# A change to a kernel

A Trainium2 kernel in raw Bass. Each change is traced through the code before it is run; then its result is given, and at the end why.

## The inputs

From the reference program:

~~~python
D_MODEL = 1024
BATCH = 1
SEQ = 1024
DEPTH = 2
DEC_BATCH = 8
DEC_SEQ = 8
PAST_LEN = 4096
PAGE_SIZE = 128
N_MIXERS = 2
N_ATT_LAYERS = (DEPTH + 1) // 2
N_SG_LAYERS = DEPTH // 2
HEAD_DIM = 128
N_HEADS = D_MODEL // HEAD_DIM
N_KV_HEADS = 2
GROUP = N_HEADS // N_KV_HEADS
IDX_HEADS = 4
IDX_DIM = 64
IDX_SCALE = (IDX_DIM ** -0.5) * (IDX_HEADS ** -0.5)
TOPK_MAX = 256
Q_BLOCK = 64
CHUNK = 128
SG_WIDTH = D_MODEL
SG_GROUPS = 8
SG_GROUP_DIM = SG_WIDTH // SG_GROUPS
D_FF = -(-8 * D_MODEL // (3 * 256)) * 256
ATT_SIZES = (N_HEADS * HEAD_DIM, N_KV_HEADS * HEAD_DIM, N_KV_HEADS * HEAD_DIM,
             IDX_HEADS * IDX_DIM, IDX_DIM, IDX_HEADS)
ATT_IN = sum(ATT_SIZES)
ATT_SPLITS = tuple(int(c) for c in np.cumsum(ATT_SIZES)[:-1])
EPS = 1e-6
kernel_name = "dsa_gmlp_hybrid_decode_step"
_drawn_inputs = setup_inputs
def setup_inputs(seed: int = 0) -> dict:
    key = jax.random.key(seed)
    ks = jax.random.split(key, 24)
    n_pages = PAST_LEN // PAGE_SIZE
    n_used = DEC_BATCH * n_pages
    n_pool = n_used + n_used // 4
    f32 = jnp.float32
    def nrm(k, shape, scale=1.0):
        return jax.random.normal(k, shape, f32) * scale
    perm = jax.random.permutation(ks[0], n_pool)
    page_table = perm[:n_used].reshape(DEC_BATCH, n_pages).astype(jnp.int32)
    return {
        "x_prompt": nrm(ks[1], (BATCH, SEQ, D_MODEL)),
        "x_sample": nrm(ks[2], (DEC_BATCH, DEC_SEQ, D_MODEL)),
        "cache_k": nrm(ks[3], (N_ATT_LAYERS, n_pool, PAGE_SIZE, N_KV_HEADS, HEAD_DIM)),
        "cache_v": nrm(ks[4], (N_ATT_LAYERS, n_pool, PAGE_SIZE, N_KV_HEADS, HEAD_DIM)),
        "cache_kidx": nrm(ks[5], (N_ATT_LAYERS, n_pool, PAGE_SIZE, IDX_DIM)),
        "page_table": page_table,
        "norm_mix": 1.0 + nrm(ks[6], (DEPTH, D_MODEL), 0.02),
        "norm_ffn": 1.0 + nrm(ks[7], (DEPTH, D_MODEL), 0.02),
        "att_w_in": nrm(ks[8], (N_ATT_LAYERS, D_MODEL, ATT_IN), D_MODEL ** -0.5),
        "att_q_norm": 1.0 + nrm(ks[9], (N_ATT_LAYERS, HEAD_DIM), 0.02),
        "att_k_norm": 1.0 + nrm(ks[10], (N_ATT_LAYERS, HEAD_DIM), 0.02),
        "att_w_out": nrm(ks[11], (N_ATT_LAYERS, N_HEADS * HEAD_DIM, D_MODEL), (N_HEADS * HEAD_DIM) ** -0.5),
        "sg_w_in": nrm(ks[12], (N_SG_LAYERS, D_MODEL, 2 * SG_WIDTH), D_MODEL ** -0.5),
        "sg_v_norm": 1.0 + nrm(ks[13], (N_SG_LAYERS, SG_WIDTH), 0.02),
        "sg_w_s": nrm(ks[14], (N_SG_LAYERS, SG_GROUPS, CHUNK, CHUNK), CHUNK ** -0.5),
        "sg_b_s": 1.0 + nrm(ks[15], (N_SG_LAYERS, SG_GROUPS, CHUNK), 0.1),
        "sg_w_out": nrm(ks[16], (N_SG_LAYERS, SG_WIDTH, D_MODEL), SG_WIDTH ** -0.5),
        "ffn_w_gu": nrm(ks[17], (DEPTH, D_MODEL, 2 * D_FF), D_MODEL ** -0.5),
        "ffn_w_down": nrm(ks[18], (DEPTH, D_FF, D_MODEL), D_FF ** -0.5),
    }
def setup_inputs(seed=0):
    import zlib
    import numpy as np
    out = dict(_drawn_inputs(seed))
    spreads = {}
    factors = {'norm_ffn': 2.799, 'att_q_norm': 8.0, 'sg_v_norm': 7.514, 'sg_b_s': 3.913}
    for name, (base, spread) in spreads.items():
        noise = np.random.default_rng([zlib.crc32(name.encode()), seed]).standard_normal(out[name].shape)
        drawn = base * np.exp(spread * noise) if base else spread * noise
        out[name] = __import__('jax').numpy.asarray(drawn.astype(out[name].dtype))
    for name, factor in factors.items():
        out[name] = (out[name] * factor).astype(out[name].dtype)
    return out
~~~

## The kernel

This version passes the check below. Parts that the changes do not touch are left out, as marked.

~~~python
from contextlib import ExitStack
import numpy as np
import concourse.bass as bass
from concourse import mybir
F32 = mybir.dt.float32
F32R = mybir.dt.float32r
BF16 = mybir.dt.bfloat16
I32 = mybir.dt.int32
ALU = mybir.AluOpType
ACT = mybir.ActivationFunctionType
AX = mybir.AxisListType
P = 128
D = 1024
KT = D // P
# ... lines 15 to 17 left out
TOK = SEQ + NS
# ... lines 19 to 33 left out
NC3 = len(CHUNKS)
NTT = SEQ // P + 1
QT, KTILE, VTILE, QITILE, KITILE = 0, 8, 10, 12, 14
NPROJ = 12
KIW = ID + IH
IDX_TILES = 3
SP_TILES = tuple(range(TOPK // P, SEQ // P))
SP_OFF = {i: sum((j + 1) * P for j in SP_TILES if j < i) for i in SP_TILES}
# ... lines 42 to 47 left out
LATE = 2
# ... lines 49 to 52 left out
class Scope:
# ... lines 54 to 62 left out
    def sb(self, name, shape, dtype=F32, side="left"):
        return self.ctx.enter_context(self.nc.sbuf_tensor(f"{self.name}_{name}", shape, dtype, side=side))
    def over(self, name, shape, dtype, offset):
        return self.nc.alloc_sbuf_tensor_at(f"{self.name}_{name}", shape, dtype, offset=offset)
    def ps(self, name, shape, dtype=F32):
        return self.ctx.enter_context(self.nc.psum_tensor(f"{self.name}_{name}", shape, dtype))
    def sem(self, name):
        s = self.ctx.enter_context(self.nc.semaphore(f"{self.name}_{name}"))
        self.sems.append(s)
        return s
# ... lines 73 to 81 left out
    def at(self, S, name, shape, dtype, slot, more=0):
        return S.over(name, shape, dtype, self.base + slot * self.SLOT + more)
# ... lines 84 to 90 left out
class Rstd:
    def __init__(self, S, sums, columns, width, name="", like=None, out=None):
        self.sums, self.width = sums, width
        if like is None:
            self.mean, self.root, self.y, self.a, self.r = (S.sb(name + n, [P, columns]) for n in
                                                            ("mean", "root", "rinv", "newton", "rstd"))
        else:
            self.mean, self.root, self.y, self.a = (v[:, out[1]] for v in (like.mean, like.root, like.y, like.a))
            self.r = out[0][:, out[1]]
        self.root_ready, self.link = S.sem(name + "root_ready"), S.sem(name + "rstd_link")
        self.READY = 6
    def scalar(self, nc, act):
        act.wait_ge(self.link, 1)
        nc.scalar.activation(self.root[:, :], self.mean[:, :], ACT.Sqrt).then_inc(self.root_ready, 1)
    def vector(self, nc, dve):
        self.begin(nc, dve)
        self.rest(nc, dve)
    def begin(self, nc, dve):
        nc.vector.tensor_scalar(self.mean[:, :], self.sums, 1.0 / self.width, EPS, ALU.mult, ALU.add).then_inc(self.link, 1)
    def rest(self, nc, dve):
        dve.wait_ge(self.root_ready, 1)
        nc.vector.reciprocal(self.y[:, :], self.root[:, :]).then_inc(self.link, 1)
        dve.wait_ge(self.link, 2)
        nc.vector.tensor_tensor(self.a[:, :], self.y[:, :], self.y[:, :], ALU.mult).then_inc(self.link, 1)
        dve.wait_ge(self.link, 3)
        nc.vector.tensor_tensor(self.a[:, :], self.a[:, :], self.mean[:, :], ALU.mult).then_inc(self.link, 1)
        dve.wait_ge(self.link, 4)
        nc.vector.tensor_scalar(self.a[:, :], self.a[:, :], -0.5, 1.5, ALU.mult, ALU.add).then_inc(self.link, 1)
        dve.wait_ge(self.link, 5)
        nc.vector.tensor_tensor(self.r[:, :], self.a[:, :], self.y[:, :], ALU.mult).then_inc(self.link, 1)
def column_sums(nc, out, squares, ones):
    for t in range(NTT):
# ... lines 123 to 128 stand in the diff
        last = nc.tensor.matmul(out[:, t * P:(t + 1) * P - skip], columns[:, t:t + 1].to_broadcast([P, P]),
                                ident[:, skip:P], start=True, stop=True)
    return last
def squares(norm, nc, act):
    for k in range(KT):
        if k >= 2:
            act.wait_ge(norm.sq_added, max(1, k - 2))
        nc.scalar.activation(norm.sq[k % 2], norm.x(k), ACT.Square).then_inc(norm.sq_ready, 1)
def add_squares(norm, nc, dve):
    dve.wait_ge(norm.sq_ready, 2)
    nc.vector.tensor_tensor(norm.acc, norm.sq[0], norm.sq[1], ALU.add).then_inc(norm.sq_added, 1)
    for k in range(2, KT):
        dve.wait_ge(norm.sq_ready, k + 1)
        dve.wait_ge(norm.sq_added, k - 1)
        nc.vector.tensor_tensor(norm.acc, norm.acc, norm.sq[k % 2], ALU.add).then_inc(norm.sq_added, 1)
class LateNorm:
    PIECES = ((0, 4, 0), (4, 8, 1), (8, NTT, 0))
    def __init__(self, S, x, gain, width, g, tmp, hi, lo, rows=None):
        self.x, self.gain, self.g, self.hi, self.lo = x, gain, g, hi, lo
        self.sq, self.acc = [tmp[:, 0, :], tmp[:, 1, :]], tmp[:, 2, :]
        self.rows = S.sb("rstd_rows", [P, TOK]) if rows is None else rows
        self.spread, self.sums = S.ps("spread", [P, 512]), S.ps("sums", [P, 512])
# ... lines 151 to 165 left out
        for i, (t0, t1, bank) in enumerate(self.PIECES):
# ... lines 167 to 174 left out
        for i, (t0, t1, bank) in enumerate(self.PIECES):
# ... lines 176 to 192 left out
    def __init__(self, T, W, name, tile, primed=True, ahead=2, columns=P):
        self.W, self.tile, self.primed, self.ahead, self.columns = W, tile, primed, ahead, columns
# ... lines 195 to 206 left out
def first_tile(nc, pe, W, banks, x_parts, x_ready, products, columns=P, made=0):
    for k in range(KT):
        if k >= made:
            pe.wait_ge(x_ready, k + 1 - made)
# ... lines 211 to 219 left out
HALF = KH * P
B11, T1, T2, B21, T3, B22, T4 = range(7)
# ... lines 222 to 224 left out
FRESH = (True, True, True, False, True, True, False)
# ... lines 226 to 231 stand in the diff
    def hi(self, i, k):
# ... lines 233 to 235 left out
DOWN = (B11, B21, T2, T3, T1, T4, B22)
# ... lines 237 to 246 left out
def ffn_operands(S, arena, ahead, later=True):
    tiles = {piece: ahead[:, n, :] for n, piece in enumerate(AHEAD)}
    if later:
        rest = arena.at(S, "x_later", [P, 14, TOK], F32R, 0)
        late = [(i, k) for i in (T3, B22, T4) for k in range(KH)] + [(T2, KH - 1), (B21, KH - 1)]
        tiles.update({piece: rest[:, n, :] for n, piece in enumerate(late)})
    return Operands(tiles)
# ... lines 254 to 259 left out
    for at, pieces in GATE_SLOTS.items():
# ... lines 261 to 268 left out
class Ahead:
    def __init__(self, S, xT, order, ahead, ops, gain, sq_acc, sq, saved):
        self.xT, self.order, self.ops, self.gain, self.sq_acc, self.sq, self.saved = xT, order, ops, gain, sq_acc, sq, saved
        self.steps, self.splits, self.takes, made = [], [], [], []
        for o in order:
            before, own = [p for p in made if p in ahead], (B11, o) if o < KH else (B21, o - KH)
            made = [(T1, o)] if o < KH else [(i, o - KH) for i in (T2, T3, T4)]
# ... lines 276 to 280 left out
        self.squared, self.added, self.scaled, self.hi_ready, self.lo_ready, self.made = (
            S.sem(n) for n in ("squared", "sq_added", "scaled", "op_hi", "op_lo", "op_sum"))
# ... lines 283 to 298 left out
    def scalar(self, nc, act, j, ready, count):
        before, own, _ = self.steps[j]
# ... lines 301 to 314 left out
    def take(self, nc, dve, i, k):
        first, second, far = (block_of(self.xT, n, k) for n in (T1, T3, B22))
        if i == T1:
            dve.wait_ge(self.lo_ready, self.split_count(B11, k))
            nc.vector.tensor_tensor(first, second, first, ALU.subtract).then_inc(self.made, 1)
        elif i == T2:
            dve.wait_ge(self.scaled, self.scaled_count(k + KH))
            dve.wait_ge(self.lo_ready, self.split_count(T1, k))
            nc.vector.tensor_tensor(first, far, first, ALU.subtract).then_inc(self.made, 1)
        elif i == T3:
            dve.wait_ge(self.made, self.take_count(T1, k))
            nc.vector.tensor_tensor(second, far, second, ALU.subtract).then_inc(self.made, 1)
        else:
            dve.wait_ge(self.made, self.take_count(T2, k))
            dve.wait_ge(self.lo_ready, self.split_count(B21, k))
            own = block_of(self.xT, T4, k)
            nc.vector.tensor_tensor(own, own, first, ALU.subtract).then_inc(self.made, 1)
    def vector(self, nc, dve, j):
        before, own, made = self.steps[j]
        for piece in before:
            self.low(nc, dve, *piece)
        if j:
            dve.wait_ge(self.squared, j + 1)
            if j >= 2:
                dve.wait_ge(self.added, j - 1)
            nc.vector.tensor_tensor(self.sq_acc, self.sq_acc, self.sq, ALU.add).then_inc(self.added, 1)
        self.low(nc, dve, *own)
        for piece in made:
            self.take(nc, dve, *piece)
# ... lines 344 to 360 stand in the diff
        def _(sp):
            def load(n):
                if n - 2 > 0:
                    sp.wait_ge(w_lo_ready, n - 2)
                weight_tile(sp, n, W.as_tile(n % 2), w_loaded[n % 2])
# ... lines 366 to 369 left out
            if back is not None:
                for n in range(KT):
                    sp.dma_start(xT[:, n, :], back[:, n, :]).then_inc(x_back[n], 16)
            for n in range(KT):
                sp.wait_ge(evacuated, NC3 * (n + 1))
                sp.dma_start(x_saved[:, n, :], xT[:, n, :]).then_inc(saved[n], 16)
# ... lines 376 to 401 left out
        def _(dve):
# ... lines 403 to 406 left out
            def drain(n):
                if back is not None:
                    dve.wait_ge(x_back[n], 16)
# ... lines 410 to 413 left out
            if source is not None:
                for k in range(made, KT):
                    dve.wait_ge(src_hi, k + 1 - made)
# ... lines 417 to 420 left out
            for n in range(2, KT):
                split(n)
                early.vector(nc, dve, n - 2)
                drain(n - 1)
            nxt.low(nc, dve)
# ... lines 426 to 433 stand in the diff
                if n == 0 and source is not None:
                    first_tile(nc, pe, W, banks, x_parts, src_lo, products, made=made)
# ... lines 436 to 438 left out
                for c, (a, w) in enumerate(CHUNKS):
                    if n >= 2:
                        pe.wait_ge(evacuated, NC3 * (n - 2) + c + 1)
                    for k in range(KT):
                        for j, (part, m) in enumerate(W.parts(n % 2)):
                            last = nc.tensor.matmul(banks[NC3 * (n % 2) + c][:, 0:w], part[:, k * P:(k + 1) * P],
# ... lines 445 to 453 stand in the diff
    LAST = FT - 1
# ... lines 455 to 457 left out
    OUTS = len(FOLDED_OUTS)
    SETS = len(sets)
    tiles = tuple(k + h for k in range(KH) for h in (0, KH))
    with Scope(nc, name) as S:
        ops = ffn_operands(S, arena, ahead)
        wh, wl = (arena.at(S, n, [P, 3, HALF], F32R, 14, 12 * HALF * i) for i, n in enumerate(("w_hi_more", "w_lo_more")))
        E, rows, both, g0 = (arena.at(S, n, [P, w], F32, 14, 24 * HALF + more) for n, w, more in (
            ("w_sum", HALF, 0), ("rows", TOK, 4 * HALF), ("t_u2", TOK, 4 * HALF + 4 * TOK), ("gate0", H2, 4 * HALF + 8 * TOK)))
        u4 = arena.at(S, "u4", [P, H2], F32, 34)
        more_sums = arena.at(S, "more_sums", [P, H2 + 2 * P], F32, 34)
# ... lines 468 to 474 stand in the diff
        stage_hi = [xT[:, t, 0:H2].bitcast(F32R) for t in STAGE_TILES + (0,)]
        stage_lo = [xT[:, t, H2:TOK].bitcast(F32R) for t in STAGE_TILES] + [xT[:, 1, 0:H2].bitcast(F32R)]
        acc = S.ps("acc", [P, 8 * 512])
# ... lines 478 to 484 stand in the diff
        xw_hi, xw_lo, t_made = S.sem("xw_hi"), S.sem("xw_lo"), S.sem("t_made")
        last_squared, last_scaled, summed, spread, rows_ready = (
            S.sem(n) for n in ("last_squared", "last_scaled", "summed", "spread", "rows_ready"))
# ... lines 488 to 502 left out
        d_copied, d_added, x_back, back_added = (S.sem(n) for n in ("d_copied", "d_added", "x_back", "back_added"))
# ... lines 504 to 537 left out
        def read_of(z, n):
            if z < OUTS:
                return (d_copied, len(COPIES) * z + COPIES.index(n) + 1) if n in COPIES else (d_added, len(ADDS) * z + ADDS.index(n) + 1)
            return d_added, len(ADDS) * OUTS + PRODUCTS * (z - OUTS) + n + 1
# ... lines 542 to 546 left out
        bank_of = lambda z, n: ((3 if z % 2 else 0), 1, 2)[{0: 0, 2: 0, 4: 0, 6: 0, 1: 1, 3: 2, 5: 2}[n]]
# ... lines 548 to 560 stand in the diff
            def load_set(n):
# ... lines 562 to 565 left out
            def store_act(n):
                sp.wait_ge(act_ready, 2 * n + 2)
                sp.dma_start(a_kept[n, :, 0:H2], a0).then_inc(act_stored, 16)
                sp.dma_start(a_kept[n, :, H2:TOK], a1).then_inc(act_stored, 16)
            def store_last():
                sp.wait_ge(act_ready, 2 * LAST + 2)
                sp.dma_start(a_kept[LAST, :, 0:H2], b21).then_inc(act_stored, 16)
                sp.dma_start(a_kept[LAST, :, H2:TOK], b22).then_inc(act_stored, 16)
            def keep(m, i):
                sp.wait_ge(kept_lo, kept_count(m, i))
                if i == T1:
                    sp.dma_start(o_kept[m, i, :, 0:H2], xT[:, 0, 0:H2]).then_inc(stage_stored[3], 16)
# ... lines 578 to 723 left out
        def _(act):
# ... lines 725 to 730 left out
            def w_high(n, i, source, ready, need, free):
# ... lines 732 to 734 left out
                nc.scalar.activation(w_parts(i)[0], source, ACT.Copy).then_inc(w_hi_ready, 1)
# ... lines 736 to 747 left out
            def high_22(n, free):
                if isinstance(n, int) and n == 0:
                    w_high(n, 6, A22, own.loaded[1], 16, free)
                else:
# ... lines 752 to 758 stand in the diff
                act.wait_ge(ready, n + 1)
# ... lines 760 to 769 left out
            nc.scalar.activation(rows[:, :], xT[:, KT - 1, :], ACT.Square).then_inc(last_squared, 1)
            act.wait_ge(last_squared, 1)
            act.wait_ge(last_saved, 16)
            nc.scalar.activation(xT[:, KT - 1, :], xT[:, KT - 1, :], ACT.Copy, scale=gain[:, KT - 1:KT]).then_inc(last_scaled, 1)
# ... lines 774 to 929 left out
        def _(dve):
# ... lines 931 to 934 left out
            def take(i):
                k = KH - 1
                first, second = block_of(xT, T1, k), block_of(xT, T3, k)
                if i == T2:
                    dve.wait_ge(last_scaled, 1)
                    nc.vector.tensor_tensor(first, block_of(xT, B22, k), first, ALU.subtract).then_inc(t_made, 1)
                elif i == T3:
                    dve.wait_ge(last_scaled, 1)
                    nc.vector.tensor_tensor(second, block_of(xT, B22, k), second, ALU.subtract).then_inc(t_made, 1)
                else:
                    dve.wait_ge(t_made, sum_later(T2, k))
                    dve.wait_ge(xw_lo, split_count(B21, k))
                    own_block = block_of(xT, T4, k)
                    nc.vector.tensor_tensor(own_block, own_block, first, ALU.subtract).then_inc(t_made, 1)
# ... lines 949 to 1070 left out
            sum_1(0)
# ... lines 1072 to 1087 stand in the diff
            R.rest(nc, dve)
            for k in range(KH - 1):
                low(T3, k)
# ... lines 1091 to 1225 left out
            for z in range(SETS):
                more, adds, backs = z + 1 < SETS, z >= OUTS, OUTS <= z < 2 * OUTS
# ... lines 1228 to 1271 left out
            def drain(q):
                o = tiles[q]
                z = SETS - OUTS + FOLDED_OUTS.index(o % KH)
                for n in (6, 1, 5, 4):
                    dve.wait_ge(*read_of(z, n))
# ... lines 1277 to 1286 left out
            if nxt is not None:
                nxt.low(nc, dve)
            if coming is not None:
# ... lines 1290 to 1298 stand in the diff
            FREE_NOW = {3: t_ready, 5: u2_ready, 6: c22_ready}
            def product(n, p, first):
                if not (first and NEEDS[p] == A_1):
# ... lines 1302 to 1307 left out
                for k in range(KH):
                    if first and (p, k) in SPLIT_LATER:
                        pe.wait_ge(xw_lo, split_count(p, k))
                    for c in range(2):
                        for j, (w, x) in enumerate(((w_hi, ops.hi), (w_hi, ops.lo), (w_lo, ops.hi))):
                            last = nc.tensor.matmul(bank(2 * PAIR[p] + c)[:, 0:QC], w[:, k * P:(k + 1) * P],
                                                    x(p, k)[:, c * QC:(c + 1) * QC],
                                                    start=FRESH[p] and k == 0 and j == 0, stop=k == KH - 1 and j == 2,
# ... lines 1316 to 1324 stand in the diff
                if i == 2:
# ... lines 1326 to 1371 left out
            for q in range(len(tiles)):
                pe.wait_ge(d_lo_ready, flat_count(q))
                if q < 2:
                    for n in ((6, 1), (5,))[q]:
                        pe.wait_ge(*read_of(SETS - 2 if n == 6 else SETS - 1, n))
                steps = [(c, k) for c in range(NC3) for k in range(NFLAT)] if q else [(c, k) for k in range(NFLAT) for c in range(NC3)]
                for c, k in steps:
# ... lines 1379 to 1383 left out
                    hi, lo = (ops.tiles[n] for n in FLAT_TILES[k])
                    for j, (part, x) in enumerate(((W.hi, hi), (W.hi, lo), (W.lo, hi))):
                        last = nc.tensor.matmul(bank(NC3 * (q % 2) + c)[:, 0:w], part[:, q % 2, k * P:(k + 1) * P],
                                                x[:, a:a + w],
# ... lines 1388 to 1397 stand in the diff
        tr = [S.ps(f"tr{i}", [P, 512]) for i in range(4)]
        gain_nat, gain_tr = S.sb("gain_nat", [GAINS * KT, P]), S.ps("gain_tr", [P, 512])
# ... lines 1400 to 1405 left out
        rows = lambda n: P if n < TILES else NS
# ... lines 1407 to 1461 left out
def store_stage(nc, xT, y_prompt, y_sample, arena, g):
# ... lines 1463 to 1465 left out
    DEEP, HALF = 4, D // 2
    with Scope(nc, "store") as S:
# ... lines 1468 to 1472 left out
        rows = lambda n: P if n < TILES - 1 else NS
# ... lines 1474 to 1499 left out
        def _(sp):
            for n in range(TILES):
                for h in range(2):
                    sp.wait_ge(copied[h], n + 1)
                    sp.dma_start(dst(n, h), y_nat[0:rows(n), n % DEEP, h * HALF:(h + 1) * HALF]).then_inc(stored[n % DEEP][h], 16)
# ... lines 1505 to 1507 left out
class MixWeights:
    ROW = (0, 64, 96)
    HIGH = P
    def __init__(self, S, arena, ws_nat):
# ... lines 1512 to 1515 left out
        self.ones = arena.at(S, "bias_ones", [self.HIGH, P], BF16, 16, 6 * KT * P + 4 * KT * NS)
        self.ws_loaded, self.bias_loaded, self.small_loaded = S.sem("ws_loaded"), S.sem("bias_loaded"), S.sem("small_loaded")
# ... lines 1518 to 1524 stand in the diff
    wi = w_in.rearrange("(k p) (n c) -> n p k c", p=P, c=P)
    column = lambda n: n if n < KH else n + KH
    SPLIT_LATER = later_than(GATE_AHEAD)
    with Scope(nc, "sgin") as S:
        ops = gate_operands(S, arena, x_low)
        rows, both = arena.at(S, "rows", [P, TOK], F32, 12), arena.at(S, "t_u2", [P, TOK], F32, 13)
        wh, wl = (arena.at(S, n, [P, 3, HALF], F32R, 30, 12 * HALF * i) for i, n in enumerate(("w_hi_more", "w_lo_more")))
        E, v_acc, v_sq = (arena.at(S, n, [P, w], F32, 30, 24 * HALF + more) for n, w, more in (
# ... lines 1533 to 1544 stand in the diff
        slot = lambda part, more, i: part[:, i // 2, HALF * (i % 2):HALF * (i % 2 + 1)] if i < 4 else more[:, i - 4, :]
        w_parts = lambda i: (slot(W.hi, wh, i), slot(W.lo, wl, i))
        xw_hi, xw_lo, t_made = S.sem("xw_hi"), S.sem("xw_lo"), S.sem("t_made")
        last_squared, last_scaled, summed, spread, rows_ready = (
            S.sem(n) for n in ("last_squared", "last_scaled", "summed", "spread", "rows_ready"))
# ... lines 1550 to 1792 left out
        def _(dve):
# ... lines 1794 to 1797 left out
            def take(i):
                k = KH - 1
                first, second = block_of(xT, T1, k), block_of(xT, T3, k)
                if i == T2:
                    dve.wait_ge(last_scaled, 1)
                    nc.vector.tensor_tensor(first, block_of(xT, B22, k), first, ALU.subtract).then_inc(t_made, 1)
                elif i == T3:
                    dve.wait_ge(last_scaled, 1)
                    nc.vector.tensor_tensor(second, block_of(xT, B22, k), second, ALU.subtract).then_inc(t_made, 1)
                else:
                    dve.wait_ge(t_made, sum_later(T2, k))
                    dve.wait_ge(xw_lo, split_count(B21, k))
                    own_block = block_of(xT, T4, k)
                    nc.vector.tensor_tensor(own_block, own_block, first, ALU.subtract).then_inc(t_made, 1)
# ... lines 1812 to 1889 left out
            sum_1(0)
# ... lines 1891 to 1906 stand in the diff
            R.rest(nc, dve)
            low(T3, KH - 2)
            w_low(0, 5, A_S4, A12)
            low(T3, KH - 1)
# ... lines 1911 to 2025 left out
        def _(pe):
            def product(n, p):
# ... lines 2028 to 2036 left out
                for k in range(KH):
                    if n == 0 and (p, k) in SPLIT_LATER:
                        pe.wait_ge(xw_lo, split_count(p, k))
                    for c in range(2):
                        for j, (w, x) in enumerate(((w_hi, ops.hi), (w_hi, ops.lo), (w_lo, ops.hi))):
                            last = nc.tensor.matmul(bank(2 * PAIR[p] + c)[:, 0:QC], w[:, k * P:(k + 1) * P],
                                                    x(p, k)[:, c * QC:(c + 1) * QC],
                                                    start=FRESH[p] and k == 0 and j == 0, stop=k == KH - 1 and j == 2,
# ... lines 2045 to 2053 stand in the diff
                if i == 2:
# ... lines 2055 to 2119 left out
                nc.tensor.matmul(bank(4)[:, t:t + 1], v_acc[:, a:a + P], g["ones"][:, 0:1], start=True, stop=True)
            nc.tensor.matmul(bank(4)[0:NS, NTT - 1:NTT], v_acc[:, SEQ:TOK], g["ones"][:, 0:1], start=True,
                             stop=True).then_inc(v_right_sums, 1)
# ... lines 2123 to 2140 left out
                        last = nc.tensor.matmul(bank(1)[:, t:t + 1], v_acc[:, t * P:(t + 1) * P], g["ones"][:, 0:1], start=True,
                                                stop=True)
# ... lines 2143 to 2147 left out
    def __init__(self, S, name, sets, level, by_act, by_dve, first=0, junk=None):
        self.sets, self.level, self.by_act, self.by_dve, self.first = sets, level, by_act, by_dve, first
# ... lines 2150 to 2156 left out
        self.begun, self.added, self.counted, self.compared, self.dropped, self.leveled, self.settled = (
            S.sem(f"{name}_{n}") for n in ("limits", "added", "counted", "compared", "dropped", "leveled", "settled"))
# ... lines 2159 to 2208 left out
        level, at = self.level[:, :], 5 + len(self.sets)
# ... lines 2210 to 2219 left out
        self.above, self.at, self.keep_ready, self.ranked, self.kept, self.selected, self.written = (
            S.sem(f"{name}_{n}") for n in ("above", "at", "keep_ready", "ranked", "kept", "selected", "written"))
# ... lines 2222 to 2251 left out
        self.all, self.at = proj[:, :, :].rearrange("p t n -> p (t n)"), 3 * TOK
    def take(self, n):
        self.at += n
        assert self.at <= NPROJ * TOK
        return self.all[:, self.at - n:self.at]
# ... lines 2257 to 2277 left out
        self.W = W
        self.full = w_in[:, 0:KITILE * P].rearrange("(k p) (n c) -> n p k c", p=P, c=P)
        self.last = w_in.rearrange("(k p) n -> p k n", p=P)[:, :, KITILE * P:KITILE * P + KIW]
# ... lines 2281 to 2299 left out
        self.rows = cache_kidx.rearrange("n (r k) d -> (n r) (k d)", k=UK)
# ... lines 2301 to 2315 left out
        acc = S.ps("acc", [P, 2 * NC3 * 512])
# ... lines 2317 to 2440 left out
    rows = lambda n: P if n < NTT - 1 else NS
# ... lines 2442 to 2478 left out
        bank = lambda i: banks[:, 512 * i:512 * (i + 1)]
        logits, tr, part = [bank(0), bank(1)], [bank(2), bank(3)], [bank(4), bank(5)]
        wb, small = S.ps("wb", [P, 512]), S.ps("small", [P, 512])
        products, relu_ready, summed, masked = (S.sem(n) for n in ("products", "relu_ready", "summed", "masked"))
# ... lines 2483 to 2561 left out
            nc.tensor.matmul(wb[:, 0:NS * IH], g["ones"][0:IH, :], w_row[:, :, :, :].rearrange("p b q h -> p (b q h)"),
                             start=True, stop=True).then_inc(wb_ready, 1)
# ... lines 2564 to 2675 left out
        self.sums, n = sums, 2 * NTT
# ... lines 2677 to 2686 left out
        at = self.LINKS * p
# ... lines 2688 to 2697 left out
def search_stage(nc, proj, q_gain, k_gain, W, weights, x_parts, rows, v_nat, k_outs, Ss, ms, spread, r_kept, ring,
                 Sp, last_level, g):
    k_p, k_s = k_outs
    HEADS = NH + NKV
# ... lines 2702 to 2722 left out
        gain = S.sb("gain", [P, 2])
# ... lines 2724 to 2729 left out
        count, total, at_s, first, keep = (S.sb(n, [P, w]) for n, w in (("count", 3), ("total", 1), ("at_s", 1), ("first", 1),
                                                                         ("keep", 2)))
        k_nat = proj[:, VTILE, 0:2 * NKV * HD].rearrange("p (s x) -> p s x", s=2)
        sq = proj[:, VTILE + 1, :]
        acc = S.ps("acc", [P, 2 * NC3 * 512])
        banks = [acc[:, 512 * i:512 * (i + 1)] for i in range(2 * NC3)]
        small, tr = S.ps("small", [P, 512]), S.ps("tr", [P, 512])
        sums, r_tr = small[:, 0:HEADS * NTT], tr[0:2 * NTT, 0:P]
        R = PairRstd(S, sums)
# ... lines 2739 to 2744 left out
        added, swapped, totalled, dropped, leveled, settled, exact = (
            S.sem(n) for n in ("added", "swapped", "totalled", "dropped", "leveled", "settled", "exact"))
        above, at, above_counted, crossed, tail, selected, sp_zero = (
            S.sem(n) for n in ("above", "at", "above_counted", "crossed", "tail", "selected", "sp_zero"))
# ... lines 2749 to 3079 left out
SPLIT_HEADS = 5
# ... lines 3081 to 3305 left out
UW = UK * NKV * HD
OWN = 6
# ... lines 3308 to 3317 left out
        spare = proj[:, VTILE:, :].rearrange("p t n -> p (t n)")
        own = self.own = S.sb("ring", [P, OWN, UW], side="right")
        self.slot = [own[:, OWN - 1 - j, :] for j in range(OWN)] + [spare[:, j * UW:(j + 1) * UW] for j in range(RING - OWN)]
# ... lines 3321 to 3323 left out
        self.rows = {"k": cache_k.rearrange("n (r k) h d -> (n r) (k h d)", k=UK),
                     "v": cache_v.rearrange("n (r k) h d -> (n r) (k h d)", k=UK)}
    def gather(self, pool, u):
        kind, pr, c, half = self.uses[u]
# ... lines 3328 to 3332 left out
def sample_attention_stage(nc, proj, v_nat, ms, spread, ring, Sp, level, mp, g):
# ... lines 3334 to 3355 left out
        pr, j = group_of(S + 1)
        return [(pr, j)] + ([(pr, PG - 1)] if j == STEPS - 1 else [])
    turns = [("k", 0, q) for q in range(4)]
    for S in range(LAST):
# ... lines 3360 to 3362 left out
    with Scope(nc, "satt") as S:
        qs = S.sb("qs", [P, NB, NKV, GR, NQ])
        KT_ = S.sb("KT", [P, 2, 4, 512])
        prob = S.sb("prob", [P, 2, PAST + NS])
        probT = S.sb("probT", [P, PR, 512])
        early = Search(S, "early", [(Sp[:, SP_OFF[i]:SP_OFF[i] + (i + 1) * P], (i + 1) * P) for i in SP_TILES[:-LATE]], level,
                       (3, 2), (1, 0))
        spare = KT_[:, :, :, :].rearrange("p s q n -> p (s q n)")
        at = lambda i: spare[:, 768 * i:768 * (i + 1)]
# ... lines 3372 to 3578 left out
            def bank(pr, i):
                use = SB * pr + i
                dve.wait_ge(scored, use + 1)
                if pr >= 2:
                    dve.wait_ge(p_turned, PG * (pr - 2) + i + 1)
                w = 512 if i < STEPS else NS
                nc.vector.tensor_scalar(prob[:, pr % 2, i * 512:i * 512 + w], sc[use % 2][:, 0:w], 0.0, None, ALU.add, ALU.max,
                                        accum_out=tops[:, pr % 2, i:i + 1]).then_inc(sc_copied, 1)
# ... lines 3587 to 3649 left out
def trunk(nc, a, o):
    with Scope(nc, "trunk") as T, nc.allow_non_contiguous_dma(reason="a few small vectors and 8 x 8 blocks"):
        g = {"ones": T.sb("ones", [P, P]), "ident": T.sb("ident", [P, P])}
        g["gains"] = T.sb("gains", [P, GAINS * KT])
        gain = lambda i: g["gains"][:, i * KT:(i + 1) * KT]
        rows_of = lambda v: v.rearrange("a (k p) -> (a k) p", p=P)
        unit_row, pt = T.sb("unit_row", [P, NB, UNITS], I32), T.sb("pt", [P, NB, UNITS], I32)
        pt_loaded = T.sem("pt_loaded")
        x_kept = nc.dram_tensor("x_kept", (P, KT, TOK), F32, kind="Internal").ap()
        x_saved = [nc.dram_tensor(f"x_saved{i}", (P, KT, TOK), F32, kind="Internal").ap() for i in range(3)]
# ... lines 3660 to 3666 stand in the diff
            pairs = S.sb("x_pairs", [P, KT, 2, TOK], F32R, side="right")
# ... lines 3668 to 3676 left out
        attout, sgin, sgout = (tiles_of(w) for w in (a["att_w_out"][0], a["sg_w_in"][0], a["sg_w_out"][0]))
        gate_tiles = sgin
        sgin = lambda eng, n, dst, sem: gate_tiles(eng, KH * n, dst, sem)
# ... lines 3680 to 3684 left out
        with Scope(nc, "att") as A:
            arena = Arena(aligned(nc.sbuf_base))
            proj = A.sb("proj", [P, NPROJ, TOK])
            X, I, cache = Scope(nc, "attx"), Scope(nc, "idx"), Scope(nc, "cache")
            X.__enter__()
            H = Scope(nc, "attxm")
            H.__enter__()
            x_parts, W, rows = parts(H), Weights(H, "w"), H.sb("rows", [P, TOK], side="right")
            weights = InWeights(X, W, a["att_w_in"][0])
            first = Next(X, W, "index", weights.tile, columns=KIW)
# ... lines 3695 to 3706 left out
            with Scope(nc, "masks") as C:
# ... lines 3708 to 3726 left out
                xT, W = T.sb("xT", [P, KT, TOK], side="right"), Weights(T, "w")
                x = lambda k: xT[:, k, :]
                first = {n: Next(T, W, n, t, True, {"sgout": 1}.get(n, 2))
# ... lines 3730 to 3755 stand in the diff
       "att_q_norm", "att_k_norm", "att_w_out", "sg_w_in", "sg_v_norm", "sg_w_s", "sg_b_s", "sg_w_out", "ffn_w_gu",
       "ffn_w_down")
OUTS = {
    "y_prompt": (1, SEQ, D), "y_sample": (NB, NQ, D), "k_prompt": (1, 1, SEQ, NKV, HD), "v_prompt": (1, 1, SEQ, NKV, HD),
# ... lines 3760 to 3773 left out
~~~

## The check

Each version is built for the chip and then run in the instruction-level simulator with its race detector on. The run must end, and the outputs must be finite and agree with the reference within bounds. A version can fail by a data race, a semaphore race, a deadlock, NaN or inf, wrong values, a read of memory that it has not written, or a refusal by the build. The simulator fills memory that was never written with NaN and refuses most reads of bytes that still belong to an earlier tile. The race detector takes semaphore waits and drains, with what follows from them, as order. Queue order serves between TensorE's matmuls and transposes, except in the row-tile case below; on another engine it does not order a compute instruction's write after an earlier compute instruction's read, whatever the distance. It also counts as data races, when nothing orders them, two engines on one PSUM bank and 32-partition quadrant, reads included; two matmuls from different row tiles of one tiling mode into one bank and quadrant; and two Pool instructions in which different Q7 cores both read or both write the same 16 partitions, the cores being counted from each operand's start partition. A wait on an engine's compute instruction covers its earlier compute instructions. Most reads of SBUF or PSUM bytes last written under another tensor's name are refused, padding included.

## Change 1, to the kernel above

~~~diff
--- before.py
+++ after.py
@@ -123,6 +123,11 @@
         a = min(t * P, TOK - P)
         last = nc.tensor.matmul(out[:, t:t + 1], squares[:, a:a + P], ones[:, 0:1], start=True, stop=True)
     return last
+def column_sums_wide(nc, out, squares, ones):
+    for t in range(NTT):
+        a = min(t * P, TOK - P)
+        last = nc.tensor.matmul(out[:, t:t + SUM_W], squares[:, a:a + P], ones[:, 0:SUM_W], start=True, stop=True)
+    return last
 def spread_rows(nc, out, columns, ident):
     for t in range(NTT):
         skip = t * P - min(t * P, TOK - P)
@@ -226,6 +231,7 @@
 OPERANDS = PRODUCTS * KH
 AHEAD = [(i, k) for i in (B11, T1) for k in range(KH)] + [(i, k) for i in (T2, B21) for k in range(KH - 1)]
 SUMS_LATER = [(i, KH - 1) for i in (T2, T3, T4)]
+SUM_W = 96
 class Operands:
     def __init__(self, tiles):
         self.tiles = tiles
@@ -344,17 +350,17 @@
     def vector_rest(self, nc, dve):
         for piece in self.rest:
             self.low(nc, dve, *piece)
-def residual_stage(nc, name, W, own, x_parts, weight_tile, xT, x_saved, last_saved, gain, early_sums, spare, ops, g, nxt, source=None, made=0, back=None):
+def residual_stage(nc, name, W, own, x_parts, weight_tile, xT, x_saved, last_saved, gain, spare, ops, g, nxt, source=None, made=0, back=None):
     with Scope(nc, name) as S:
         hi, lo = x_parts
-        acc, sums = S.ps("acc", [P, 2 * NC3 * 512]), S.ps("sums", [P, 512])
+        acc = S.ps("acc", [P, 2 * NC3 * 512])
         banks = [acc[:, 512 * i:512 * (i + 1)] for i in range(2 * NC3)]
         products, evacuated = S.sem("products"), S.sem("evacuated")
         w_loaded = [S.sem("w_loaded0"), S.sem("w_loaded1")]
         w_hi_ready, w_lo_ready = S.sem("w_hi_ready"), S.sem("w_lo_ready")
         saved = [S.sem(f"saved{n}") for n in range(KT - 1)] + [last_saved]
         src_hi, src_lo = S.sem("src_hi"), S.sem("src_lo")
-        summed, x_back = S.sem("summed"), [S.sem(f"x_back{n}") for n in range(KT)]
+        x_back = [S.sem(f"x_back{n}") for n in range(KT)]
         early = Ahead(S, xT, list(range(KT - 1)), AHEAD, ops, gain, spare[0], spare[1], saved)
         block = S.block()
         @block.sync
@@ -426,8 +432,6 @@
             early.vector(nc, dve, KT - 2)
             early.vector_rest(nc, dve)
             drain(KT - 1)
-            dve.wait_ge(summed, 1)
-            nc.vector.tensor_copy(early_sums[:, :], sums[:, 0:NTT])
         @block.tensor
         def _(pe):
             for n in range(KT):
@@ -445,9 +449,7 @@
                                                     x_parts[m][:, k, a:a + w],
                                                     start=(k == 0 and j == 0), stop=(k == KT - 1 and j == 2))
                     last.then_inc(products, 1)
-            pe.wait_ge(early.added, KT - 2)
-            column_sums(nc, sums, spare[0], g["ones"]).then_inc(summed, 1)
-def ffn_stage(nc, name, W, own, xT, x_saved, last_saved, a_kept, o_kept, gain, early_sums, arena, ahead, w_gu, w_down, g, nxt=None, coming=None):
+def ffn_stage(nc, name, W, own, xT, x_saved, last_saved, a_kept, o_kept, gain, sq_before, arena, ahead, w_gu, w_down, g, nxt=None, coming=None):
     gu = w_gu.rearrange("(k p) (n c) -> n p k c", p=P, c=P)
     dn = w_down.rearrange("(k p) (n c) -> n p k c", p=P, c=P)
     dn_pairs = w_down.rearrange("(m h p) (n c) -> n h p m c", h=2, p=P, c=P)
@@ -468,7 +470,7 @@
         back = arena.at(S, "x_back", [P, 2, TOK], F32, 14, 28 * HALF)
         other_raw = arena.at(S, "other_raw", [P, 2, 3 * P], F32, 14, 28 * HALF + 8 * TOK)
         t, u2 = both[:, 0:H2], both[:, H2:TOK]
-        sums_in, mean_in = S.sb("sums_in", [P, NTT]), S.sem("mean_in")
+        sq_total = S.sem("sq_total")
         c22, g1, c21, a0, a1 = (xT[:, i, H2:TOK] for i in (0, 1, 2, 4, 5))
         b21, b22 = (xT[:, i, 0:H2] for i in (4, 5))
         raw_block = {B11: a0, T1: a0, T2: a0, T3: a1, B21: b21, T4: b21, B22: b22}
@@ -478,7 +480,7 @@
         bank = lambda i: acc[:, 512 * i:512 * (i + 1)]
         pair = lambda i: acc[:, 1024 * i:1024 * (i + 1)].rearrange("p (c n) -> p c n", c=2)[:, :, 0:QC]
         two = lambda v: v.rearrange("p (c n) -> p c n", c=2)
-        R = Rstd(S, sums_in[:, :], NTT, D)
+        R = Rstd(S, bank(6)[:, 0:NTT], NTT, D)
         A11, A12, A21, A22 = W.raw[:, 0, 0:HALF], W.raw[:, 0, HALF:D], W.raw[:, 1, 0:HALF], W.raw[:, 1, HALF:D]
         slot = lambda part, more, i: part[:, i // 2, HALF * (i % 2):HALF * (i % 2 + 1)] if i < 4 else more[:, i - 4, :]
         w_parts = lambda i: (slot(W.hi, wh, i), slot(W.lo, wl, i))
@@ -548,13 +550,12 @@
         SPLIT_LATER = later_than(AHEAD)
         split_count = lambda i, k: SPLIT_LATER.index((i, k)) + 1
         sum_later = lambda i, k: SUMS_LATER.index((i, k)) + 1
-        early_summed = S.sem("early_summed")
         if coming is not None:
-            next_low, next_gain, next_saved, next_last = coming
+            next_low, next_gain, next_saved, next_last, sq_acc = coming
             saved = [S.sem(f"saved{o}") for o in range(KT - 1)] + [next_last]
-            sq_acc, sq = arena.at(S, "sq_acc", [P, TOK], F32, 18), arena.at(S, "sq", [P, TOK], F32, 19)
+            sq = arena.at(S, "sq", [P, TOK], F32, 19)
             early = Ahead(S, xT, [o for o in tiles if o != KT - 1], GATE_AHEAD, gate_operands(S, arena, next_low), next_gain,
-                          sq_acc[:, :], sq[:, :], saved)
+                          sq_acc, sq[:, :], saved)
         block = S.block()
         @block.sync
         def _(sp):
@@ -752,7 +753,9 @@
                     w_high(n, 6, A22, w_loaded[1], 16 * n, free)
             def copy_t(n):
                 act.wait_ge(products, PRODUCTS * n + 1)
-                if not (isinstance(n, int) and n == 0):
+                if isinstance(n, int) and n == 0:
+                    act.wait_ge(sq_total, 1)
+                else:
                     act.wait_ge(u2_ready, n)
                 nc.scalar.activation(two(t), pair(0), ACT.Copy).then_inc(t_ready, 1)
             def silu(n, gate, ready, done):
@@ -1072,16 +1075,16 @@
             w_low(0, 2, A_S1, E[:, :])
             sum_3(0)
             sum_2(0)
+            dve.wait_ge(last_squared, 1)
+            nc.vector.tensor_tensor(rows[:, :], rows[:, :], sq_before, ALU.add).then_inc(sq_total, 1)
             take(T2)
             w_low(0, 3, A_S2, E[:, :])
             low(T2, KH - 1)
             low(B21, KH - 1)
             w_low(0, 6, A_22, A22)
+            take(T3)
             dve.wait_ge(summed, 1)
-            nc.vector.tensor_tensor(sums_in[:, :], bank(6)[:, 0:NTT], early_sums[:, :], ALU.add).then_inc(mean_in, 1)
-            dve.wait_ge(mean_in, 1)
             R.begin(nc, dve)
-            take(T3)
             take(T4)
             w_low(0, 4, A_S3, A21)
             sum_4(0)
@@ -1290,9 +1293,6 @@
                 early.vector(nc, dve, KT - 2)
                 early.vector_rest(nc, dve)
             drain(len(tiles) - 1)
-            if coming is not None:
-                dve.wait_ge(early_summed, 1)
-                nc.vector.tensor_copy(early_sums[:, :], bank(6)[:, 0:NTT])
         @block.tensor
         def _(pe):
             FREE = {0: g0_ready, 1: u4_ready, 2: c12_ready, 4: c21_ready}
@@ -1316,9 +1316,9 @@
                                                     skip_group_check=True)
                 last.then_inc(products, 1)
             product(0, 0, True)
-            pe.wait_ge(last_squared, 1)
-            column_sums(nc, bank(6), rows, g["ones"]).then_inc(summed, 1)
             product(0, 1, True)
+            pe.wait_ge(sq_total, 1)
+            column_sums_wide(nc, bank(6), rows, g["ones"]).then_inc(summed, 1)
             product(0, 2, True)
             pe.wait_ge(R.link, R.READY)
             for i, (t0, t1, b) in enumerate(((0, 4, 7), (4, 8, 6), (8, NTT, 7))):
@@ -1388,10 +1388,6 @@
                                                 start=(k == 0 and j == 0), stop=(k == NFLAT - 1 and j == 2))
                     if k == NFLAT - 1:
                         last.then_inc(d_products, 1)
-            if coming is not None:
-                pe.wait_ge(early.added, KT - 2)
-                pe.wait_ge(*read_of(SETS - 1, 6))
-                column_sums(nc, bank(6), sq_acc, g["ones"]).then_inc(early_summed, 1)
 def load_stage(nc, x_prompt, x_sample, gains, x_nat, xT, g, nxt):
     TILES = SEQ // P
     with Scope(nc, "load") as S:
@@ -1518,7 +1514,7 @@
 V_PLACE = (4, 6, 0, 2, 5, 7, 1, 3)
 TURN_ORDER = (5, 6, 7, 0, 1, 2, 3, 4, 8)
 RIGHT_TILES = 3
-def gate_stage(nc, W, own, nxt, xT, last_saved, gain, v_gain, early_sums, arena, x_low, u_kept, v_rstd, M, x_parts, sgv_out, w_in, w_s,
+def gate_stage(nc, W, own, nxt, xT, last_saved, gain, v_gain, sq_before, arena, x_low, u_kept, v_rstd, M, x_parts, sgv_out, w_in, w_s,
                b_s, g):
     SETS = KT
     LAST = SETS - 1
@@ -1533,12 +1529,12 @@
             ("w_sum", HALF, 0), ("v_acc", TOK, 4 * HALF), ("v_sq", H2, 4 * HALF + 4 * TOK)))
         t, u2 = both[:, 0:H2], both[:, H2:TOK]
         u4 = t
-        sums_in, mean_in = S.sb("sums_in", [P, NTT]), S.sem("mean_in")
+        sq_total = S.sem("sq_total")
         acc = S.ps("acc", [P, 8 * 512])
         bank = lambda i: acc[:, 512 * i:512 * (i + 1)]
         pair = lambda i: acc[:, 1024 * i:1024 * (i + 1)].rearrange("p (c n) -> p c n", c=2)[:, :, 0:QC]
         two = lambda v: v.rearrange("p (c n) -> p c n", c=2)
-        R = Rstd(S, sums_in[:, :], NTT, D)
+        R = Rstd(S, bank(6)[:, 0:NTT], NTT, D)
         V_right = Rstd(S, bank(4)[:, 5:NTT], NTT, D, "v_right_", like=R, out=(v_rstd, slice(5, NTT)))
         V_left = Rstd(S, bank(1)[:, 0:5], NTT, D, "v_left_", like=R, out=(v_rstd, slice(0, 5)))
         A11, A12, A21, A22 = W.raw[:, 0, 0:HALF], W.raw[:, 0, HALF:D], W.raw[:, 1, 0:HALF], W.raw[:, 1, HALF:D]
@@ -1891,16 +1887,16 @@
             w_low(0, 2, A_S1, E[:, :])
             sum_3(0)
             sum_2(0)
+            dve.wait_ge(last_squared, 1)
+            nc.vector.tensor_tensor(rows[:, :], rows[:, :], sq_before, ALU.add).then_inc(sq_total, 1)
             take(T2)
             w_low(0, 3, A_S2, E[:, :])
             low(T2, KH - 1)
             low(B21, KH - 1)
             w_low(0, 6, A_22, A22)
+            take(T3)
             dve.wait_ge(summed, 1)
-            nc.vector.tensor_tensor(sums_in[:, :], bank(6)[:, 0:NTT], early_sums[:, :], ALU.add).then_inc(mean_in, 1)
-            dve.wait_ge(mean_in, 1)
             R.begin(nc, dve)
-            take(T3)
             take(T4)
             w_low(0, 4, A_S3, A21)
             sum_4(0)
@@ -2045,9 +2041,9 @@
                                                     skip_group_check=True)
                 last.then_inc(products, 1)
             product(0, 0)
-            pe.wait_ge(last_squared, 1)
-            column_sums(nc, bank(6), rows, g["ones"]).then_inc(summed, 1)
             product(0, 1)
+            pe.wait_ge(sq_total, 1)
+            column_sums_wide(nc, bank(6), rows, g["ones"]).then_inc(summed, 1)
             product(0, 2)
             pe.wait_ge(R.link, R.READY)
             for i, (t0, t1, b) in enumerate(((0, 4, 7), (4, 8, 6), (8, NTT, 7))):
@@ -3660,7 +3656,6 @@
         u_kept = nc.dram_tensor("u_kept", (KT, P, TOK), F32, kind="Internal").ap()
         a_kept = [nc.dram_tensor(f"a_kept{i}", (FT, P, TOK), F32, kind="Internal").ap() for i in range(2)]
         o_kept = [nc.dram_tensor(f"o_kept{i}", (FOLDED, PRODUCTS, P, TOK), F32, kind="Internal").ap() for i in range(2)]
-        early_sums = T.sb("early_sums", [P, NTT])
         last_saved = [T.sem(f"last_saved{i}") for i in range(3)]
         r_kept = nc.dram_tensor("r_kept", ((NH + NKV) // 2, 2 * NTT, P), F32, kind="Internal").ap()
         def parts(S):
@@ -3730,26 +3725,28 @@
                          for n, t in (("attout", attout), ("ffn0", ffn[0]), ("sgin", sgin), ("sgout", sgout), ("ffn1", ffn[1]))}
                 x_parts = arena.at(T, "x_hi", [P, KT, TOK], F32R, 12), arena.at(T, "x_lo", [P, KT, TOK], F32R, 0)
                 prompt_attention_stage(nc, proj, v_nat, Sp, level, mp, last_level, xT, x_kept, v_outs, x_parts, first["attout"], g)
+            sums_at = [arena.at(T, f"sq_before{n}", [P, TOK], F32, slot, more)[:, :] for n, (slot, more) in
+                       enumerate(((KT, 0), (18, 0), (14, 28 * HALF + 4 * TOK)))]
             ahead = [arena.at(T, f"x_ahead{i}", [P, len(AHEAD), TOK], F32R, 20) for i in range(2)]
             x_low = arena.at(T, "x_low", [P, 20, TOK], F32R, 0)
             with Scope(nc, "attoutx") as X:
-                residual_stage(nc, "attout", W, first["attout"], x_parts, attout, xT, x_saved[0], last_saved[0], gain(2), early_sums,
-                               (proj[:, KT, :], proj[:, KT + 1, :]), ffn_operands(X, arena, ahead[0], False), g, first["ffn0"], source=proj, made=SPLIT_HEADS)
+                residual_stage(nc, "attout", W, first["attout"], x_parts, attout, xT, x_saved[0], last_saved[0], gain(2),
+                               (sums_at[0], proj[:, KT + 1, :]), ffn_operands(X, arena, ahead[0], False), g, first["ffn0"], source=proj, made=SPLIT_HEADS)
         with Scope(nc, "rest") as F:
             F.sb("arena", [P, Arena.SIZE // 4])
-            ffn_stage(nc, "ffn0", W, first["ffn0"], xT, x_saved[0], last_saved[0], a_kept[0], o_kept[0], gain(2), early_sums, arena, ahead[0],
+            ffn_stage(nc, "ffn0", W, first["ffn0"], xT, x_saved[0], last_saved[0], a_kept[0], o_kept[0], gain(2), sums_at[0], arena, ahead[0],
                       a["ffn_w_gu"][0], a["ffn_w_down"][0], g, first["sgin"],
-                      coming=(x_low, gain(1), x_saved[2], last_saved[2]))
+                      coming=(x_low, gain(1), x_saved[2], last_saved[2], sums_at[1]))
             with Scope(nc, "sg") as G:
                 v_rstd = G.sb("v_rstd", [P, NTT])[:, :]
                 M = MixWeights(G, arena, W.raw[:, 1, :])
                 pr = tuple(arena.at(G, n, [P, KT, TOK], F32R, KT * i) for i, n in enumerate(("x_hi", "x_lo")))
-                gate_stage(nc, W, first["sgin"], first["sgout"], xT, last_saved[2], gain(1), gain(4), early_sums, arena, x_low, u_kept,
+                gate_stage(nc, W, first["sgin"], first["sgout"], xT, last_saved[2], gain(1), gain(4), sums_at[1], arena, x_low, u_kept,
                            v_rstd, M, pr, o["sgv_sample"].rearrange("a b q d -> (a b q) d"), a["sg_w_in"][0], a["sg_w_s"][0], a["sg_b_s"][0], g)
-                spare = arena.at(G, "spare", [P, 2, TOK], F32, 16)
-                residual_stage(nc, "sgout", W, first["sgout"], pr, sgout, xT, x_saved[1], last_saved[1], gain(3), early_sums,
-                               (spare[:, 0, :], spare[:, 1, :]), ffn_operands(G, arena, ahead[1], False), g, first["ffn1"], back=x_saved[2])
-            ffn_stage(nc, "ffn1", W, first["ffn1"], xT, x_saved[1], last_saved[1], a_kept[1], o_kept[1], gain(3), early_sums, arena, ahead[1],
+                square = arena.at(G, "square", [P, TOK], F32, 16)
+                residual_stage(nc, "sgout", W, first["sgout"], pr, sgout, xT, x_saved[1], last_saved[1], gain(3),
+                               (sums_at[2], square[:, :]), ffn_operands(G, arena, ahead[1], False), g, first["ffn1"], back=x_saved[2])
+            ffn_stage(nc, "ffn1", W, first["ffn1"], xT, x_saved[1], last_saved[1], a_kept[1], o_kept[1], gain(3), sums_at[2], arena, ahead[1],
                       a["ffn_w_gu"][1], a["ffn_w_down"][1], g)
             store_stage(nc, xT, o["y_prompt"], o["y_sample"], arena, g)
 INS = ("x_prompt", "x_sample", "cache_k", "cache_v", "cache_kidx", "page_table", "norm_mix", "norm_ffn", "att_w_in",
~~~

### Trace

1. Hunks in order.
 - `column_sums_wide`: nine matmuls, each writing `out[:, t:t + SUM_W]`; `SUM_W = 96`.
 - `residual_stage`: the PSUM tile `sums`, semaphore `summed`, the final DVE copy and the final PE sums go; `early_sums` leaves the signature.
 - `ffn_stage`: `sums_in`, `mean_in`, `early_summed` go; `sq_total` comes; R reads `bank(6)[:, 0:NTT]`; `sq_acc` comes in through `coming`; `copy_t(0)` waits for `sq_total`; DVE adds `sq_before` into `rows`; `take(T3)` moves ahead of the wait on `summed`; PE sums move after product 1.
 - `gate_stage`: the same, without a change in a copy on ACT.
 - `trunk`: `early_sums` goes; three `sq_before` tiles at slot 8, at slot 18, and at slot 14 + 28·HALF + 4·TOK; `square` at slot 16.

2. Wide sums. `ones` is [128,128], so `ones[:, 0:96]` is inside it. With NTT = 9, t = 0 writes columns 0 to 95, t = 4 writes 4 to 99, t = 8 writes 8 to 103. Does a later matmul spoil an earlier column? Matmul t+1 begins at column t+1, so column t keeps matmul t's result for t = 0 to 7, and column 8 holds t = 8. Each has `start=True`, so each overwrites. By the Trainium skill's PSUM page, `first_mm` clears bits and not data, so column t survives the next clear. Column 103 is below 512, within one bank. The last tile starts at `min(1024, 960) = 960`, as in `column_sums`. Values are right.

3. Does the bank-wide clear hurt an open group? Bank 6 is half of pair 3. The old sums sat in bank 6 before `product(0, 1)`, and DVE read them after `summed` while PE could already be in products 1 and 2; the old order was therefore free of conflict only with those products off bank 6. The new place is between products 1 and 2, so only product 2 can run beside R.begin's read. After it comes `pe.wait_ge(R.link, R.READY)` with READY = 6, and only then the spread into banks 7, 6, 7. R.begin's read is the first increment of `link`, so that spread write is ordered after it.

4. Values of the total. `sq_acc` in `Ahead.vector` receives one square per step, with `added` reaching KT - 2 = 6 for seven tiles. `rows` holds the square of tile KT - 1 on ACT. The add is elementwise, [P, TOK] by [P, TOK], in place at equal positions. The sum over partitions of the sum is what the two former sums added up to. All operands are F32 in SBUF; R.begin's `tensor_scalar` has one PSUM input, which VectorE may read.

5. Ordering of `rows`. ACT increments `last_squared`; DVE has `dve.wait_ge(last_squared, 1)`; PE has `pe.wait_ge(sq_total, 1)`. The next writing of `rows` belongs to the spreading of the rstd, behind R.link, which is behind `summed`. Closed by the wait at READY.

6. Across stages: `sq_before` is written by the previous stage and no instruction there waits on its last add any more. Is the read ordered? Formerly `early_sums` was written by the very last DVE copy of a stage and read by DVE in the next stage, with no semaphore on that copy; the end of a block already carried that order. The lines of `Scope` and the block end are left out, and the stage boundary is the same for the new bytes.

7. Slot 8, `sq_before0`. Earlier `proj[:, KT, :]` served there. `x_hi` covers slots 12 to 19, `x_lo` 0 to 7, `x_ahead` 20 to 33, `spare[1]` is proj tile 9. No overlap in the residual stage. In ffn0, `x_later` covers slots 0 to 13: n = 0 to 3 are T3, 4 to 7 B22, 8 to 11 T4, then (T2,3), (B21,3). So slot 8 becomes (T4, 0). Is it written before the add reads it? On DVE the add precedes `take(T2)` and the printed T3 splits, and the printed early splits are (T2,3) and (B21,3), slots 12 and 13. The ACT half of the split of (T4,0) is in left-out lines; T4 is the last operand product and comes after B22. If it follows `copy_t(0)` or R.scalar (`act.wait_ge(self.link, 1)`), both lie behind `sq_total`. The printed lines show no earlier writer.

8. Slot 18, `sq_before1`. It has the address of the former `sq_acc`, and `sq` stays at 19, so ffn0 itself is unchanged. In the gate stage `rows` is at 12, `both` at 13, `wh` from 30; `bias_ones` at slot 16 ends at 6144 + 2048 + 256 = 8448 bytes, below two slots of 4352 = 8704, so it stops short of 18. Slot 18 lies in `x_low` and may hold a late gate operand. Operands split ahead in ffn0 could not use 18, since `sq_acc` was live there. A late piece such as (T2,3) needs `t_made`, which comes from `take(T2)`, after the add on DVE; the wait covers the add. GATE_SLOTS and the ACT order are left out, so an early (B21,3) there cannot be excluded from print.

9. `sq_before2`. E spans 24·HALF to 28·HALF, `rows` 28·HALF to 28·HALF + 4·TOK, and `both` begins at 28·HALF + 4·TOK: exactly `sq_before2`. In sgout, 14336 + 4352 = 18688 bytes past slot 14 is 18.29 slots, ending at 19.29, clear of `x_lo` (8 to 15), `square` (16) and `ahead` (20). In ffn1, `t` overwrites it by ACT. Is that after the read? `act.wait_ge(sq_total, 1)` in `copy_t(0)` closes it, and u2's first writing depends on t. The name under which it is read, `sq_before2`, is the one it was written under, since the same AP is passed.

10. Deadlock. ACT stops in `copy_t(0)` for `sq_total`; DVE must get through `w_low(0, 2, ...)`, which needs ACT's `w_high` of piece 2 first. Lines 774 to 929 are left out; nothing printed puts that `w_high` after `copy_t(0)`. `last_squared` precedes `last_scaled`, which `take(T2)` already awaited at this point. PE needs `sq_total` after products 0 and 1, whose weights DVE supplies before the add. DVE's wait on `summed` then needs only products 0 and 1, plus the add. No cycle in the printed lines.

11. `take(T3)` earlier. It waits for `last_scaled` and increments `t_made` between T2 and T4, matching SUMS_LATER. Only R.begin and its wait are passed; neither touches xT. Closed.

12. Removed names: `summed` in the residual, `early_summed`, `mean_in` and `sums_in` lose every printed writer and waiter together. `coming` is a five-tuple on both ends. The residual stage frees a PSUM tile.

13. Forecast: no fault is established. The riskiest new access is the DVE read of `sq_before2` under `t`, closed by `act.wait_ge(sq_total, 1)`. What remains are unseen ACT orders for slots 8 and 18, where a data race would be the first failure.

Verdict before the run: it passes the check (chance of passing: 77 in 100).

### Result

The version passed the check. It also gave the right result on a Trainium2 chip.

## Why change 1 passed

A near version read memory that it had not written, or went out of bounds:

~~~text
RuntimeError: Attempt to read data for sbuf tensor rest_sq_before0_11125 (id: 119) accessed memory that's potentially conflicting with
  - att_proj (line 64, 
~~~

From that version to this one:

~~~diff
--- before.py
+++ after.py
@@ -552,9 +552,9 @@
         sum_later = lambda i, k: SUMS_LATER.index((i, k)) + 1
         if coming is not None:
-            next_low, next_gain, next_saved, next_last = coming
+            next_low, next_gain, next_saved, next_last, sq_acc = coming
             saved = [S.sem(f"saved{o}") for o in range(KT - 1)] + [next_last]
-            sq_acc, sq = arena.at(S, "sq_acc", [P, TOK], F32, 18), arena.at(S, "sq", [P, TOK], F32, 19)
+            sq = arena.at(S, "sq", [P, TOK], F32, 19)
             early = Ahead(S, xT, [o for o in tiles if o != KT - 1], GATE_AHEAD, gate_operands(S, arena, next_low), next_gain,
-                          sq_acc[:, :], sq[:, :], saved)
+                          sq_acc, sq[:, :], saved)
         block = S.block()
         @block.sync
@@ -3726,16 +3726,16 @@
                 x_parts = arena.at(T, "x_hi", [P, KT, TOK], F32R, 12), arena.at(T, "x_lo", [P, KT, TOK], F32R, 0)
                 prompt_attention_stage(nc, proj, v_nat, Sp, level, mp, last_level, xT, x_kept, v_outs, x_parts, first["attout"], g)
+            sums_at = [arena.at(T, f"sq_before{n}", [P, TOK], F32, slot, more)[:, :] for n, (slot, more) in
+                       enumerate(((KT, 0), (18, 0), (14, 28 * HALF + 4 * TOK)))]
             ahead = [arena.at(T, f"x_ahead{i}", [P, len(AHEAD), TOK], F32R, 20) for i in range(2)]
             x_low = arena.at(T, "x_low", [P, 20, TOK], F32R, 0)
             with Scope(nc, "attoutx") as X:
                 residual_stage(nc, "attout", W, first["attout"], x_parts, attout, xT, x_saved[0], last_saved[0], gain(2),
-                               (proj[:, KT, :], proj[:, KT + 1, :]), ffn_operands(X, arena, ahead[0], False), g, first["ffn0"], source=proj, made=SPLIT_HEADS)
+                               (sums_at[0], proj[:, KT + 1, :]), ffn_operands(X, arena, ahead[0], False), g, first["ffn0"], source=proj, made=SPLIT_HEADS)
         with Scope(nc, "rest") as F:
             F.sb("arena", [P, Arena.SIZE // 4])
-            sums_at = [arena.at(F, f"sq_before{n}", [P, TOK], F32, slot, more)[:, :] for n, (slot, more) in
-                       enumerate(((KT, 0), (18, 0), (14, 28 * HALF + 4 * TOK)))]
             ffn_stage(nc, "ffn0", W, first["ffn0"], xT, x_saved[0], last_saved[0], a_kept[0], o_kept[0], gain(2), sums_at[0], arena, ahead[0],
                       a["ffn_w_gu"][0], a["ffn_w_down"][0], g, first["sgin"],
-                      coming=(x_low, gain(1), x_saved[2], last_saved[2]))
+                      coming=(x_low, gain(1), x_saved[2], last_saved[2], sums_at[1]))
             with Scope(nc, "sg") as G:
                 v_rstd = G.sb("v_rstd", [P, NTT])[:, :]
~~~

The likeliest break was the handover of partial sums between stages: the next stage now reads a whole [P, TOK] tile that another stage wrote. The deciding rule is stated with the check: "Most reads of SBUF or PSUM bytes last written under another tensor's name are refused, padding included."

The passing version makes `sums_at` once, under T, before the first `residual_stage`, and gives the same APs to both ends. `(sums_at[0], proj[:, KT + 1, :])` makes tile 0 the accumulator of "attout", and ffn0 gets `sums_at[0]` as `sq_before`. `sums_at[1]` goes through `coming=(x_low, gain(1), x_saved[2], last_saved[2], sums_at[1])` and then to `gate_stage`.

The near version accumulated in `proj[:, KT, :]`, which is `att_proj`, but ffn0 read tile 0, allocated under F as `rest_sq_before0`. The message names both. Its ffn_stage also still made its own `"sq_acc"` at slot 18 while `gate_stage` would read the second tile. That read would break the same rule, though the run stopped earlier (not run).

Inside a stage, `dve.wait_ge(last_squared, 1)`, `pe.wait_ge(sq_total, 1)` and, in `ffn_stage`, ACT's wait on `sq_total` order the add.

The trace in hindsight. Step 9 came nearest: it checks write name against read name, but for `sq_before2` alone. Steps 7 and 8 treat the first two tiles by address and lifetime and never ask that question, which is the one the near version fails.

Step 10 is false where it says `last_scaled` is one "which take(T2) already awaited at this point": the add stands before `take(T2)` in both stages. Its wait is met by the ACT Square that increments `last_squared`.

Steps 6, 7, 8 and 10 rested on left-out lines: the stage boundary, the operand splits on ACT, the gate's ACT order and the placing of `w_high`. The pass settles those doubts for the simulator, and the chip run gave the right result.

To carry over. When a change replaces a small handed-over result by a larger tile at a fixed offset, check for every such tile that the writing stage and the reading stage use the same named allocation, since most reads of SBUF bytes last written under another name are refused by this check, even at the same address.
